# A change to a kernel

A Trainium2 kernel in raw Bass. Each change is traced through the code before it is run; then its result is given, and at the end why.

## The inputs

From the reference program:

~~~python
D_MODEL = 1024
BATCH = 1
SEQ = 256
DEPTH = 2
GROUP_WIDTH = D_MODEL // 2
D_MIX = 3 * GROUP_WIDTH
ATTN_HEADS = 4
ATTN_HEAD_DIM = GROUP_WIDTH // (2 * ATTN_HEADS)
Q_BLOCK = 128
SSD_HEAD_DIM = 64
SSD_HEADS = GROUP_WIDTH // SSD_HEAD_DIM
SSD_GROUPS = 2
SSD_STATE = 128
SSD_CONV = 4
SSD_CHUNK = 128
SSD_XBC = GROUP_WIDTH + 2 * SSD_GROUPS * SSD_STATE
SC_WIDTH = GROUP_WIDTH
SC_CONV = 3
D_FF = 2816
N_EXPERTS = 8
TOP_K = 2
D_FF_EXPERT = 3584
MOE_BLOCK = 256
EPS = 1e-6
QK_WIDTH = ATTN_HEADS * 2 * ATTN_HEAD_DIM
IN_WIDTHS = (QK_WIDTH, QK_WIDTH, ATTN_HEADS * 2 * ATTN_HEAD_DIM,
             GROUP_WIDTH, SSD_XBC, SSD_HEADS,
             SC_WIDTH, SC_WIDTH, SC_WIDTH)
IN_COLS = sum(IN_WIDTHS)
IN_SPLITS = tuple(int(v) for v in np.cumsum(IN_WIDTHS)[:-1])
kernel_name = 'hymba_style_diffattn_ssd_shortconv_moe'
~~~

The reference program's inputs, by name, type and shape:

~~~text
x: float32 [1, 256, 1024]
c: float32 [1, 1024]
w_mod: float32 [2, 1024, 6144]
b_mod: float32 [2, 6144]
norm_mix_pre: float32 [2, 1024]
norm_mix_post: float32 [2, 1024]
norm_ffn_pre: float32 [2, 1024]
norm_ffn_post: float32 [2, 1024]
w_in: float32 [2, 1024, 4616]
w_out: float32 [2, 1536, 1024]
lambda_qk: float32 [2, 4, 64]
attn_subln: float32 [2, 128]
ssd_conv_w: float32 [2, 4, 1024]
ssd_conv_b: float32 [2, 1024]
ssd_dt_bias: float32 [2, 8]
ssd_a_log: float32 [2, 8]
ssd_d: float32 [2, 8]
ssd_norm: float32 [2, 512]
sconv_w: float32 [2, 3, 512]
ffn_w1: float32 [1, 1024, 2816]
ffn_w3: float32 [1, 1024, 2816]
ffn_w2: float32 [1, 2816, 1024]
moe_router: float32 [1, 1024, 8]
moe_w1: float32 [1, 8, 1024, 3584]
moe_w3: float32 [1, 8, 1024, 3584]
moe_w2: float32 [1, 8, 3584, 1024]
~~~

## The kernel

This version passes the check below. Parts that the changes do not touch are left out, as marked.

~~~python
import math
from contextlib import ExitStack
import concourse.bass as bass
from concourse import mybir
ALU = mybir.AluOpType
ACT = mybir.ActivationFunctionType
AX = mybir.AxisListType
F32 = mybir.dt.float32
F32R = mybir.dt.float32r
I32 = mybir.dt.int32
U32 = mybir.dt.uint32
P = 128
EPS = 1e-6
NEG = -1e30
D = 1024
SEQ = 256
DEPTH = 2
GW = D // 2
HEADS = 4
HD = GW // (2 * HEADS)
SH, SP_, SG, SN = 8, 64, 2, 128
# ... lines 22 to 26 left out
KT = D // P
TT = SEQ // P
NM = 6 * KT
# ... lines 30 to 33 left out
SLOT = 2048
RING = 6
# ... lines 36 to 44 left out
NCOL = len(COL_RANK) + EXTRA
SMALL = 64
NSMALL = 4
NOTHER = NE - 2 - NSMALL
# ... lines 49 to 57 stand in the diff
NOUT = len(OUTS)
TOKEN_MAJOR = ("v", "z")
WOUT_ORDER = [4, 5, 0, 1, 2, 3]
MIX_STEP = [1, 2, 3, 3, 4, 4]
# ... lines 62 to 90 left out
    16: [("attnorm", 0), ("sconv_split", 1)],
    17: [("zy", 0), ("attmix", 0), ("ssdnorm", 0)],
}
WITHIN = {0: [("ssdn", 0), ("tile", 8)], 1: [("tile", 9)], 2: [("ssdT", 0), ("tile", 10)], 3: [("tile", 11)]}
# ... lines 95 to 105 stand in the diff
        small += [("S", "w1", c, 0), ("S", "w1", c, 1), ("S", "w3", c, 0), ("S", "w3", c, 1)]
        if c:
            small += [("S", "w2", c - 1, 0), ("S", "w2", c - 1, 1)]
    small += [("S", "w2", NSMALL * NCH - 1, 0), ("S", "w2", NSMALL * NCH - 1, 1)]
    slots = []
    for ch in range(NCH):
        behind = [3, 1 if ch == 0 else 3, 6, 6, 3, 3] if ch < NCH - 1 else [6, 6, 6, 6, 2, 0]
        for (kind, half), n in zip([("w1", 0), ("w1", 1), ("w3", 0), ("w3", 1), ("w2", 0), ("w2", 1)], behind):
            slots.append(("B", kind, ch, half))
            slots += small[:n]
            del small[:n]
    assert not small and len(slots) == G_SLOTS
    return slots
GROUP = group()
AT = {slot: g for g, slot in enumerate(GROUP)}
LAST_C = NSMALL * NCH - 1
def steps_at(*steps):
    table = {}
    for g, step in steps:
        table.setdefault(min(g, G_SLOTS - 1), []).append(step)
# ... lines 126 to 150 left out
GROUP_DVE = steps_at(*[(AT["S", "w3", c, 1] + lag(c), ("add", c)) for c in CS],
# ... lines 152 to 154 left out
                     *[(AT["B", "w2", ch, 1] + 2, ("bsum", ch)) for ch in BS],
                     (14, ("gates", 0)), (50, ("back", 0)),
                     (s_at(PLACES_C - 2) + 2, ("select", 0)), (AT["S", "w3", PLACES_C + 1, 0], ("places", 0)),
# ... lines 158 to 163 stand in the diff
    def split(l=0):
# ... lines 165 to 187 stand in the diff
            for name, j in names:
                s.append(("mod",) + tiles[j] if name == "tile" else (name, l, j))
        for i in range(NOUT):
            if i == 0:
                for _ in range(1 if l else LEAD - 1):
                    split()
            s.append(("out", l, i))
            steps(BESIDE.get(i, []))
# ... lines 196 to 204 stand in the diff
        for n in range(len(WOUT_ORDER)):
            if n == 5:
                s.append(("grow", l, 0))
                if l:
                    s.append(("grow", l, 1))
# ... lines 210 to 226 stand in the diff
                    if step[1] not in range(NQ):
                        continue
                    if step == ("down", NQ - 1):
                        s.append(("grow", l, 1))
                        s.append(("modfin", 1, 0))
                    s.append((step[0], l, step[1]))
# ... lines 233 to 247 stand in the diff
WIDE = ["pre_mix", "post_mix", "pre_ffn", "post_ffn"]
RMS_OF = dict(pre_mix=D, ssd=GW // SG, attn=2 * HD, post_mix=D, pre_ffn=D, post_ffn=D)
def lam_init(layer):
    return 0.8 - 0.6 * math.exp(-0.3 * layer)
def build(nc, x, c, w_mod, b_mod, norm_mix_pre, norm_mix_post, norm_ffn_pre, norm_ffn_post,
# ... lines 253 to 255 left out
    def k_rows(w, k0, nk, col, n):
        return w.rearrange("(t p) n -> p t n", p=P)[:, k0:k0 + nk, col:col + n]
    def out_slot(l, i):
        kind, half = OUTS[i]
# ... lines 260 to 265 stand in the diff
               "up": lambda l, q: k_rows(ffn_w1[0], 0, KT, q * 256, 256),
               "gate": lambda l, q: k_rows(ffn_w3[0], 0, KT, q * 256, 256),
               "down": lambda l, q: k_rows(ffn_w2[0], 2 * q, 2, 0, D)}
    staged_src = [of_step[name](l, i) for name, l, i in SCHED if name in of_step]
    ND = len(staged_src)
    staged_at = {step: k for k, step in enumerate(one for one in SCHED if one[0] in of_step)}
    stream = []
# ... lines 273 to 282 stand in the diff
            n_st += 1
    NS = len(stream)
    stream_of = [n for n, (kind, _, _) in enumerate(stream) if kind == "split"]
    stream_of_mod = [n for n, (kind, _, _) in enumerate(stream) if kind == "mod"]
    stream_of_pe = [n for n, (kind, _, _) in enumerate(stream) if kind == "pemod"]
    assert n_st == ND and all(kind == "split" for kind, _, _ in stream[-RING:])
# ... lines 289 to 294 left out
    assert len(JOB) == JOB_SLOTS and JOB_SLOTS % RING == 0 and JOB_SLOTS % JSTAGES == 0
    def slot_of(kind, ch):
        return JOB.index((kind, ch, 1))
# ... lines 298 to 300 left out
    def job_source(e, kind, ch, half):
        if kind == "w2":
            return w2_v[bass.ds(e, 1), :, ch * 4 + half * 2:ch * 4 + half * 2 + 2, :].rearrange("e p t n -> (e p) t n")
        v = w1_v if kind == "w1" else w3_v
        return v[bass.ds(e, 1), :, half * 4:half * 4 + 4, ch * FCH:(ch + 1) * FCH].rearrange("e p t n -> (e p) t n")
    with ExitStack() as ctx:
        def sb(name, shape, dt=F32, stack=ctx):
            return stack.enter_context(nc.sbuf_tensor(name, shape, dt))
        def sem(name):
            return ctx.enter_context(nc.semaphore(name))
        with ExitStack() as loading:
            ring = sb("weight_ring", [P, RING, SLOT], F32, loading)
        ring_lo = sb("lo_ring", [P, RING, SLOT], F32R)
        st_hi = [sb(f"stage_hi{i}", [P, SLOT], F32R) for i in range(STAGES)]
        x_tok = sb("x_tok", [P, TT, D])
        xn = sb("xn", [P, TT, D])
# ... lines 317 to 319 left out
        with ExitStack() as routing:
            h_tok = sb("h_tok", [P, TT, D], F32, routing)
        y_back = sb("y_back", [P, TT, 2, D])
# ... lines 323 to 328 left out
        gate_row = sb("gate_row", [P, D])
        gate_last = sb("gate_last", [P, D])
        modc = sb("modc", [P, DEPTH, NM])
# ... lines 332 to 338 stand in the diff
        ones = sb("ones", [P, P])
        upper = sb("upper", [P, P])
        strict = sb("strict", [P, P])
# ... lines 342 to 346 left out
        small = sb("small", [P, 3, DEPTH * SH])
        with ExitStack() as opening:
            lamq = sb("lamq", [P, DEPTH, 4, HD], F32, opening)
        sa = sb("sa", [P, FCH // P, 2 * SMALL], F32R)
        lamp = sb("lamp", [P, DEPTH, 2, HD])
        ident_r = sb("ident_r", [P, P], F32R)
        mask_r = sb("mask_r", [P, P], F32R)
        lams = sb("lams", [P, DEPTH, 2])
        lame = sb("lame", [P, DEPTH, 2])
        nlam = sb("nlam", [P, DEPTH])
        aexp = sb("aexp", [P, DEPTH * SH])
        wdt = sb("wdt", [P, DEPTH, KT, SH])
        wrt = sb("wrt", [P, KT, NE])
        sumsq = sb("sumsq", [P, DEPTH * len(RMS), 8])
        msq = sb("msq", [P, DEPTH * len(RMS), 8])
        rstd = sb("rstd", [P, DEPTH * len(RMS), 8])
# ... lines 363 to 394 left out
        ptT = m("ptT", [P, 2, SEQ])
        dtr, dta, dte_, dtu, dtl, dtz, dtv, dA, acum, nacum = (m(n, [P, TT, SH]) for n in (
            "dtr", "dta", "dte", "dtu", "dtl", "dtz", "dtv", "dA", "acum", "nacum"))
# ... lines 398 to 403 stand in the diff
        gate_ffn = m("gate_ffn", [P, D])
        f_silu = m("f_silu", [P, 2, SEQ])
        f_act = m("f_act", [P, 2, SEQ])
# ... lines 407 to 411 left out
        y_moe = m("y_moe", [P, TT, D])
# ... lines 413 to 418 left out
        y_e = m("y_e", [P, D])
        xg = m("xg", [P, D])
# ... lines 421 to 451 left out
        njf = m("njf", [P, 1])
        h_rows = nc.dram_tensor("tokens", (SEQ, D), F32, kind="Internal").ap()
        y_rows = nc.dram_tensor("moe_rows", ((NCOL + 1) * P, D), F32, kind="Internal").ap()
# ... lines 455 to 467 stand in the diff
            return (0, 1, 4, 5)[g] if (l, s) == (1, 0) else 4 + g
        def grow_bank(l, i):
            return 4 if i == 0 else 6 if l else 0
# ... lines 471 to 476 left out
        def ahead_landed(job):
            return 0 if isinstance(job, int) else job * (16 * JOB_SLOTS // RING) + 16 * G_SLOTS // RING
# ... lines 479 to 487 left out
        landed = [sem(f"weights_landed{i}") for i in range(RING)]
# ... lines 489 to 492 left out
        macc_ready = sem("macc_ready")
        mcol_done = sem("mcol_done")
        pe_mod_done = sem("pe_mod_done")
        x_landed = sem("x_landed")
        par_landed = sem("par_landed")
        wdt_landed = [sem("wdt_landed%d" % l) for l in range(DEPTH)]
# ... lines 499 to 606 left out
        def rq(l, name):
            return l * len(RMS) + RMS.index(name)
        def block_of(l, name, t):
            return TT * (len(WIDE) * l + WIDE.index(name)) + t + 1
        def col(tile, row):
            return pcol[:, tile * P + row:tile * P + row + 1]
        def cols(tile, row, n):
            return pcol[:, tile * P + row:tile * P + row + n]
        ROW_BMOD = 8
# ... lines 616 to 618 left out
        DT_BIAS, A_LOG, D_SKIP = range(3)
        NOUT_Z = OUTS.index(("z", 1)) + 1
        NOUT_V = OUTS.index(("v", 1)) + 1
        NOUT_GB = OUTS.index(("gb", 1)) + 1
        @block.sync
# ... lines 624 to 630 stand in the diff
                    sp.wait_ge({"mod": macc_ready, "pemod": pe_mod_done, "split": st_used}[kind], i + 1)
                sp.dma_start(ring[:, n % RING, :].rearrange("p (a b) -> p a b", a=src.shape[1]),
                             src).then_inc(landed[n % RING], 16)
            def load_expert(job, e):
                for i, (kind, ch, half) in enumerate(JOB):
                    s = (NS + i) % RING
                    sp.wait_ge(st_used, ahead(job) + (ND + i - RING + 1))
                    src = job_source(e, kind, ch, half)
                    sp.dma_start(ring[:, s, :].rearrange("p (a b) -> p a b", a=src.shape[1]),
# ... lines 640 to 643 left out
            for g, (who, kind, ch, half) in enumerate(GROUP):
                s = (GN + g) % RING
                sp.wait_ge(st_used, GD + g - RING + 1)
                src = job_source(big if who == "B" else smalls[ch // NCH], kind, ch % NCH, half)
                sp.dma_start(ring[:, s, :].rearrange("p (a b) -> p a b", a=src.shape[1]),
# ... lines 649 to 653 left out
            for t in range(TT):
                sp.wait_ge(x_ready, TT * (2 * DEPTH - 1) + t + 1)
# ... lines 656 to 658 left out
        def _(pool):
            nc.gpsimd.memset(ones[:], 1.0)
# ... lines 661 to 667 left out
            nc.gpsimd.affine_select(out=upper[:], in_=ones[:], compare_op=ALU.is_ge, fill=0.0,
                                    base=0, pattern=[[1, P]], channel_multiplier=-1)
            nc.gpsimd.affine_select(out=strict[:], in_=ones[:], compare_op=ALU.is_gt, fill=0.0,
# ... lines 671 to 687 left out
            def serve_blocks(l, name):
                r = rq(l, name)
                for t in range(TT):
                    pool.wait_ge(xs_ready, block_of(l, name, t))
                    nc.gpsimd.tensor_scalar(msq[:, r, t:t + 1], sumsq[:, r, t:t + 1], 1.0 / D, EPS, ALU.mult, ALU.add)
# ... lines 693 to 696 left out
            for name, l, i in SCHED:
# ... lines 698 to 751 left out
            serve_blocks(DEPTH - 1, "post_ffn")
        @block.scalar
        def _(act):
            act.wait_ge(c_landed, 16)
            nc.scalar.activation(c_act[:], c_raw[:], ACT.Silu).then_inc(c_ready, 1)
            act.wait_ge(zeroed, 1)
            loads = [(0, ROW_BMOD, b_mod.rearrange("l (t p) -> (l t) p", p=P)),
# ... lines 759 to 769 left out
            for i, v in enumerate((ssd_dt_bias, ssd_a_log, ssd_d)):
# ... lines 771 to 773 left out
            def narrow_loads():
                for l in range(DEPTH):
                    act.dma_start(wdt[:, l], k_rows(w_in[l], 0, KT, OFF["dt"], SH)).then_inc(wdt_landed[l], 16)
                act.dma_start(wrt[:], k_rows(moe_router[0], 0, KT, 0, NE)).then_inc(wrt_landed, 16)
# ... lines 778 to 780 left out
            def squares(l, name, parts, scratch):
                r = rq(l, name)
                for i, a in enumerate(parts):
# ... lines 784 to 790 left out
            def copy_projection(l, i):
                kind, half = OUTS[i]
                if kind in TOKEN_MAJOR and not half:
# ... lines 794 to 806 left out
            for name, l, i in SCHED:
                if name == "split":
                    n, k = stream_of[n_split], n_split
                    act.wait_ge(landed[n % RING], 16 * (n // RING + 1))
                    if k >= STAGES:
                        act.wait_ge(st_used, k - STAGES + 1)
                    nc.scalar.copy(st_hi[k % STAGES][:], ring[:, n % RING, :]).then_inc(hi_ready, 1)
# ... lines 814 to 851 left out
                elif name == "dec_exp":
                    act.wait_ge(row_done, 2 * l + i + 1)
                    for h in range(SH):
                        last = nc.scalar.activation(decay[:, h, :], pair(4)[:, h * P:(h + 1) * P], ACT.Exp,
                                                    bias=nacum[:, i, h:h + 1])
# ... lines 857 to 868 left out
                elif name == "exp":
                    n = P * (i % TT + 1)
                    act.wait_ge(sm_ready, NU * l + i + 1)
                    for m in range(2):
                        nc.scalar.activation(e_sb[:, i % 2, m, 0:n], s_sb[:, i % 2, m, 0:n], ACT.Exp,
                                             bias=nb[:, i % 2, m:m + 1], scale=-1.0,
# ... lines 875 to 910 left out
                elif name == "post":
                    for t in range(TT):
                        if t == 0:
                            act.wait_ge(y_first, 2 * l + i + 1)
                        else:
                            act.wait_ge(st_used, through("down", l, NQ - 1) if i else through("wout", l, len(WOUT_ORDER) - 1))
# ... lines 917 to 939 left out
            def split_of(job, i):
                n = NS + i
                act.wait_ge(landed[n % RING], ahead_landed(job) + 16 * (n // RING + 1))
                act.wait_ge(st_used, ahead(job) + (ND + i - JSTAGES + 1))
                for part in map(columns, range(2)):
                    nc.scalar.copy(jst_hi[i % JSTAGES][:, part], ring[:, n % RING, part]).then_inc(hi_ready, 1)
# ... lines 946 to 958 left out
            def expert(job, first):
# ... lines 960 to 969 left out
                if not first:
# ... lines 971 to 973 left out
                if not first:
# ... lines 975 to 978 left out
                for ch in range(1, NCH + 1):
# ... lines 980 to 982 left out
                    if first and ch == NCH - 1:
# ... lines 984 to 992 left out
                    else:
                        transposed(ch - 1)
                        if first:
# ... lines 996 to 1001 left out
            for g in range(G_SLOTS):
                n = GN + g
                act.wait_ge(landed[n % RING], 16 * (n // RING + 1))
                act.wait_ge(st_used, GD + g - JSTAGES + 1)
                for part in map(columns, range(2)):
                    nc.scalar.copy(jst_hi[g % JSTAGES][:, part], ring[:, n % RING, part]).then_inc(hi_ready, 1)
                for step, c in GROUP_ACT.get(g, ()):
# ... lines 1009 to 1063 left out
            for t in range(TT):
                act.wait_ge(ysub_done, t + 1)
                square_block(DEPTH - 1, "post_ffn", t, y_moe[:, t, :], y_back[:, :, 0, :])
        @block.vector
        def _(dve):
# ... lines 1069 to 1075 left out
            def norm(l, s):
                n = 2 * l + s
                split_too = (l, s) != (1, 1)
                for g in range(5):
                    if g < 4:
                        dve.wait_ge(xnT_ready, 4 * n + g + 1)
                        for j in range(2):
                            kt = 2 * g + j
                            nc.vector.tensor_scalar(hT[:, kt, :], ps[:, norm_bank(l, s, g), j * SEQ:(j + 1) * SEQ],
                                                    acol[:, l, s, kt:kt + 1], modc[:, l, 3 * KT * s + kt:3 * KT * s + kt + 1],
# ... lines 1086 to 1113 left out
            n_split = n_macc = 0
            dve.wait_ge(c_ready, 1)
            for name, l, i in SCHED:
                if name == "split":
# ... lines 1118 to 1120 left out
                        dve.wait_ge(st_used, k - STAGES + 1)
                    nc.vector.tensor_tensor(ring_lo[:, n % RING, :], ring[:, n % RING, :], raw(st_hi[k % STAGES][:]),
                                            ALU.subtract).then_inc(lo_ready, 1)
# ... lines 1124 to 1151 stand in the diff
                        if a <= o + KT < b:
                            nc.vector.scalar_tensor_tensor(out=acol[:, l, s], in0=modc[:, l, o + KT:o + 2 * KT], scalar=1.0,
                                                           in1=cols(1, GAIN[pre] + KT * l, KT), op0=ALU.add, op1=ALU.mult)
                        if a <= o + 2 * KT < b:
                            nc.vector.tensor_tensor(gcol[:, l, s], modc[:, l, o + 2 * KT:o + 3 * KT],
                                                    cols(1, GAIN[post] + KT * l, KT), ALU.mult)
# ... lines 1158 to 1160 left out
                elif name == "norm":
                    norm(l, i)
                elif name == "params":
# ... lines 1164 to 1169 stand in the diff
                    nc.vector.tensor_reduce(lams[:], lamp[:], AX.X, ALU.add).then_inc(lam_s, 1)
                    dve.wait_ge(lam_e, 1)
                    nc.vector.tensor_tensor(nlam[:], lame[:, :, 1], lame[:, :, 0], ALU.subtract)
                    nc.vector.drain()
                    for ll in range(DEPTH):
                        nc.vector.tensor_scalar(nlam[:, ll:ll + 1], nlam[:, ll:ll + 1], -lam_init(ll), None, ALU.add)
                        nc.vector.tensor_scalar(subc[:, ll:ll + 1], col(2, ROW_AS + ll), 1.0 - lam_init(ll), None, ALU.mult)
# ... lines 1177 to 1196 left out
                elif name == "dt_sp":
                    dve.wait_ge(dt_mm, l + 1)
                    bias = small[:, DT_BIAS, SH * l:SH * (l + 1)].unsqueeze(1).to_broadcast([P, TT, SH])
                    nc.vector.tensor_tensor(dtr[:], ps[:, SSDB, DTC:DTC + TT * SH].rearrange("p (t h) -> p t h", t=TT),
                                            bias, ALU.add)
# ... lines 1202 to 1273 left out
                elif name == "sconv":
                    two = slice(2 * i, 2 * i + 2)
                    dve.wait_ge(proj_out, NOUT * l + OUTS.index(("gb", i)) + 1)
# ... lines 1277 to 1536 left out
            def expert(job, first):
# ... lines 1538 to 1547 left out
                for i in range(2 if first else 0, 4):
                    split(i)
                for ch in range(1, NCH + 1):
# ... lines 1551 to 1558 left out
                    if ch == 3 and not first:
                        dve.wait_ge(xg_landed, job * 16)
                        places(job + 1)
                    if first and ch == NCH - 1:
                        gathered_small(1, SGATE)
                        gathered_big(2, xb_hi, xb_lo)
                    if ch < NCH:
                        split(o + 2)
                        split(o + 3)
                        if ch == 1 and not first:
# ... lines 1569 to 1572 left out
                        if first and ch == 1:
                            ranks()
                        if first and ch == 2:
                            more_jobs()
                        if first and ch == 3:
                            places_by_column()
                        if first and ch == 4:
                            select_group()
                    else:
                        transposed(ch - 1)
                        if first:
# ... lines 1584 to 1589 left out
            for g in range(G_SLOTS):
                n = GN + g
                for part, count in zip(map(columns, range(2)), parts_of(JOB_SLOTS + g)):
                    dve.wait_ge(hi_ready, count)
                    nc.vector.tensor_tensor(ring_lo[:, n % RING, part], ring[:, n % RING, part],
                                            raw(jst_hi[g % JSTAGES][:, part]), ALU.subtract).then_inc(lo_ready, 1)
                for step, c in GROUP_DVE.get(g, ()):
# ... lines 1597 to 1626 left out
                    elif step == "bsum":
                        for n_half, t in enumerate(half_order(c)):
# ... lines 1629 to 1664 left out
            dve.wait_ge(grow_ready, 2 * DEPTH)
            gated(0, y_moe[:, 0, :], gate_last)
            to_tokens(1)
            added(DEPTH - 1, "post_ffn", 0)
            gated(1, y_moe[:, 1, :], gate_last)
            added(DEPTH - 1, "post_ffn", 1)
        @block.tensor
        def _(pe):
            used = [0]
            def weights(l, name, i):
# ... lines 1675 to 1678 left out
                return [s.rearrange("p (a b) -> p a b", a=a)
                        for s in (st_hi[k % STAGES][:], ring_lo[:, stream_of[k] % RING, :])]
            mm = nc.tensor.matmul
            def product(dst, left, right, start, stop):
                (lh, ll), (rh, rl) = left, right
                mm(dst, lh, rh, start=start, stop=False)
                mm(dst, lh, rl, start=False, stop=False)
                return mm(dst, ll, rh, start=False, stop=stop)
# ... lines 1687 to 1695 left out
            def blocks_last(by_block):
                pairs = [(t, k) for k in range(2) for t in range(TT)]
                return sorted(pairs) if by_block else pairs
# ... lines 1699 to 1736 stand in the diff
                    elif l:
                        pe.wait_ge(grow_ready, 2)
                    for t in range(TT):
# ... lines 1740 to 1744 left out
                        for g in range(4):
                            for j in range(2):
                                kt = 2 * g + j
                                last = nc.tensor.transpose(
                                    ps[:, norm_bank(l, i, g), j * SEQ + t * P:j * SEQ + (t + 1) * P],
# ... lines 1750 to 1755 stand in the diff
                        keep_busy(2 if n == 2 else 1, (12, 6, 6)[n])
                elif name == "out":
                    kind, half = OUTS[i]
                    n = NOUT * l + i
                    if kind in TOKEN_MAJOR:
                        if half == 0 and n:
                            pe.wait_ge(proj_out, n)
                        wh, wl = weights(l, name, i)
                        for t in range(TT):
                            for k in range(4):
                                kt = 4 * half + k
                                s = slice(t * P, (t + 1) * P)
                                last = product(ps[:, t, :], (h_hi[:, kt, s], h_lo[:, kt, s]), (wh[:, k, :], wl[:, k, :]),
                                               kt == 0, kt == KT - 1)
# ... lines 1770 to 1782 left out
                elif name == "dt":
                    pe.wait_ge(wdt_landed[l], 16)
                    for t in range(TT):
                        for k in range(KT):
                            last = mm(ps[:, SSDB, DTC + SH * t:DTC + SH * (t + 1)], hT[:, k, t * P:(t + 1) * P], wdt[:, l, k, :],
                                      start=(k == 0), stop=(k == KT - 1))
                    last.then_inc(dt_mm, 1)
                elif name == "cum":
                    pe.wait_ge(dt_ready, l + 1)
                    for t in range(TT):
                        mm(ps[:, SSDB, ACC + SH * t:ACC + SH * (t + 1)], upper[:], dA[:, t, :], start=True, stop=True)
                    mm(ps[:, SSDB, ALC:ALC + SH], ones[:], dA[:, 0, :], start=True, stop=True).then_inc(cum_done, 1)
# ... lines 1795 to 1803 left out
                elif name == "decay":
# ... lines 1805 to 1810 left out
                    for b in range(2):
                        mm(ps[:, 4 + b, :], ident_r[:], mask_r[:].unsqueeze(1).to_broadcast([P, 4, P]), start=True, stop=False)
                        for h in range(4):
                            mm(ps[:, 4 + b, h * P:(h + 1) * P], dA[:, i, 4 * b + h:4 * b + h + 1].to_broadcast([P, P]),
                               upper[:], start=False, stop=(h == 3))
                    for g in range(SG):
                        last = mm(ps[:, SSDB, CBC + g * P:CBC + (g + 1) * P], convT[:, 4 + g, i * P:(i + 1) * P],
                                  convT[:, 6 + g, i * P:(i + 1) * P], start=True, stop=True)
                    last.then_inc(row_done, 1)
                elif name == "ssd":
                    pe.wait_ge(mt_ready, 2 * l + i + 1)
                    for h in range(SH):
                        mm(ps[:, 4, h * SP_:(h + 1) * SP_], decay[:, h, :], xdt[:, i, h * SP_:(h + 1) * SP_],
                           start=True, stop=True)
                    for g in range(SG):
                        w = slice(g * 256, (g + 1) * 256)
                        if i == 0:
                            last = mm(ps[:, 5, w], b_tok[:, g, :], xdte[:, w], start=True, stop=True)
                        else:
                            last = mm(ps[:, 5, w], convT[:, 6 + g, P:2 * P], prev[:, w], start=True, stop=True)
# ... lines 1831 to 1838 left out
                elif name == "sc":
                    h, t = i // TT, i % TT
                    n = P * (t + 1)
                    if i % (NU // 2) == 0:
                        pe.wait_ge(proj_out, NOUT * l + OUTS.index(("k", i // (NU // 2))) + 1)
                    if NU * l + i >= 1:
                        pe.wait_ge(sm_ready, NU * l + i)
                    for m in range(2):
# ... lines 1847 to 1849 left out
                        last = mm(ps[:, 6, m * SEQ:m * SEQ + n], qT[o, h, t * P:(t + 1) * P], kT[o, h, 0:n],
# ... lines 1851 to 1857 left out
                elif name == "pv":
# ... lines 1859 to 1864 left out
                    for k in range(t + 1):
                        last = mm(ps[:, 7, 256:384], ptT[:, i % 2, k * P:(k + 1) * P], v_tok[:, k, h * P:(h + 1) * P],
# ... lines 1867 to 1874 left out
                elif name == "grow":
# ... lines 1876 to 1878 left out
                    elif l == 0:
                        pe.wait_ge(mod_ready, FIN_AT[0, 3])
                        pe.wait_ge(f_ac, NQ)
                    else:
                        pe.wait_ge(mod_ready, FIN_AT[1, 1])
                    for j in range(KT):
                        last = mm(pair(grow_bank(l, i))[:, j * P:(j + 1) * P], gcol[:, l, i, j:j + 1].to_broadcast([P, P]),
                                  ident[:], start=True, stop=True)
                    last.then_inc(grow_done, 1)
                elif name == "wout":
# ... lines 1889 to 1894 left out
                    for t, k in sorted(blocks_last(True), reverse=True) if i == 0 else blocks_last(i == 5):
                        if i == 0 and (t, k) == (0, 1):
                            pe.wait_ge(proj_out, NOUT * (l + 1))
                        for half in range(2):
                            s = slice(half * 512, (half + 1) * 512)
                            last = product(ps[:, 2 * t + half, :], mix_parts(2 * r + k, t), (wh[:, k, s], wl[:, k, s]),
# ... lines 1901 to 1917 left out
                elif name == "down":
                    wh, wl = weights(l, name, i)
                    pe.wait_ge(f_l, i + 1)
                    for t, k in blocks_last(i == NQ - 1):
# ... lines 1922 to 1929 left out
            for k in range(KT):
                if k % 2 == 0:
                    pe.wait_ge(hT_ready, 4 * (2 * DEPTH - 1) + k // 2 + 1)
# ... lines 1933 to 1948 left out
            mm(ps[:, RB, 32:40], ones[:], msk[:, 1, :], start=False, stop=True).then_inc(pos_done, 1)
# ... lines 1950 to 1960 left out
            def gather_big(j):
                for g in range(2):
                    for k in range(4):
                        kt = 4 * g + k
# ... lines 1965 to 1968 left out
            def gather(job, banks=XB):
                pe.wait_ge(xg_landed, job * 16)
                for g in range(2):
                    for k in range(4):
                        kt = 4 * g + k
# ... lines 1974 to 1977 left out
            for g in range(2):
                for k in range(4):
                    kt = 4 * g + k
# ... lines 1981 to 1989 left out
            def expert(job, first=False):
# ... lines 1991 to 2005 left out
                for ch in range(NCH + 1):
                    if ch < NCH:
                        for b, kind in ((UPB, "w1"), (GATEB, "w3")):
                            if ch:
                                pe.wait_ge(m_sl if b == UPB else m_ac, job * NCH + ch)
                            for kh in range(2):
                                (wh, wl), parts = job_weights(kind)
                                for k in range(4):
                                    if k % 2 == 0:
                                        pe.wait_ge(lo_ready, parts[k // 2])
                                    kt = 4 * kh + k
# ... lines 2017 to 2050 left out
            for g, (who, kind, c, h) in enumerate(GROUP):
# ... lines 2052 to 2057 left out
                if who == "B" and kind != "w2":
                    if c and h == 0:
                        pe.wait_ge(b_out, TT * c)
                    for t, (x_hi, x_lo) in enumerate(((xe_hi, xe_lo), (xb_hi, xb_lo))):
                        for k in range(4):
                            if t == 0 and k % 2 == 0:
                                pe.wait_ge(lo_ready, parts[k // 2])
                            kt = 4 * h + k
# ... lines 2066 to 2080 left out
                elif kind != "w2":
# ... lines 2082 to 2093 left out
                    for k in range(4):
                        if k % 2 == 0:
                            pe.wait_ge(lo_ready, parts[k // 2])
                        kt = 4 * h + k
# ... lines 2098 to 2163 left out
def kernel(**inputs):
# ... lines 2165 to 2170 left out
    for name in _INS:
        a = _np.ascontiguousarray(inputs[name])
        arrays[f"in_{name}_dram"] = a
        args.append(nc.dram_tensor(f"in_{name}_dram", a.shape, _mybir.dt.from_np(a.dtype), kind="ExternalInput").ap())
    for i, (shape, dtype) in enumerate(_OUTS):
        dt = _mybir.dt.from_np(_np.dtype(dtype))
        args.append(nc.dram_tensor(f"out_{i}_dram", shape, dt, kind="ExternalOutput").ap())
# ... lines 2178 to 2180 left out
~~~

## The check

Each version is built for the chip and then run in the instruction-level simulator with its race detector on. The run must end, and the outputs must be finite and agree with the reference within bounds. A version can fail by a data race, a semaphore race, a deadlock, NaN or inf, wrong values, a read of memory that it has not written, or a refusal by the build. The simulator fills memory that was never written with NaN and refuses most reads of bytes that still belong to an earlier tile.

## Change 1, to the kernel above

~~~diff
--- before.py
+++ after.py
@@ -49,9 +49,10 @@
 LOOP_MIN, LOOP_MAX = 1 + NOTHER, 1 + NOTHER + EXTRA
 G_SLOTS = (1 + NSMALL) * JOB_SLOTS
 NQ = FF // 256
-NMOD = NM // 2
-FIRST_MOD = 2 * KT // 2
-PE_MODS = (1, 3, 5)
+PARTS = 4
+NMOD = 6 * PARTS
+FIRST_MOD = 2 * PARTS
+PE_MODS = (1, 4)
 OUTS = [("xbc", 0), ("xbc", 1), ("xbc", 2), ("xbc", 3), ("q", 0), ("k", 0), ("v", 0), ("v", 1),
         ("q", 1), ("k", 1), ("gc", 0), ("u", 0), ("gb", 0), ("gc", 1), ("u", 1), ("gb", 1),
         ("z", 0), ("z", 1)]
@@ -95,11 +96,12 @@
 TILES = {"mix0": [(0, i) for i in range(8, 20)],
          "ffn": [(0, i) for i in range(20, 24)] + [(1, i) for i in range(15)],
          "mix1": [(1, i) for i in range(15, 24)]}
-LATE = TILES["mix0"][8:]
-SUM_AT = [6, 8, 9, 10, 11, 12, 13, 14, 16]
-LATE_SUM_AT = [2, 3, 4, 4]
-FINS = {(0, 0): (0, 8), (0, 1): (8, 16), (0, 2): (16, 20), (0, 3): (20, 24),
-        (1, 0): (0, 15), (1, 1): (15, 24)}
+LATE = (0, 4)
+SUM_AT = {0: {11: [(2, 0)], 12: [(2, 1)], 14: [(3, 0)], 15: [(3, 1)]},
+          1: {7: [(3, 0)], 8: [(3, 1)], 11: [(4, 0)], 12: [(4, 1)], 16: [(5, 0), (5, 1)]}}
+LATE_SUM_AT = 4
+FINS = {(0, 0): (0, 2), (0, 1): (2, 4), (0, 2): (4, 5), (0, 3): (5, 6),
+        (1, 0): (0, 3), (1, 1): (3, 6)}
 def group():
     small = []
     for c in range(NSMALL * NCH):
@@ -158,6 +160,8 @@
                      (G_SLOTS, ("next", 0)))
 def by_pe(l, i):
     return l == 0 and i in PE_MODS
+def starts(l, i):
+    return not any(not by_pe(l, m) for m in range(i - i % PARTS, i))
 def schedule():
     s = []
     staged = [DEPTH * (NOUT + len(WOUT_ORDER)) + 3 * NQ]
@@ -165,23 +169,25 @@
         if staged[0]:
             staged[0] -= 1
             s.append(("split", l, 0))
+    def sums(l, v):
+        s.extend([("modcol", l, 2 * v), ("modcol", l, 2 * v + 1)])
     def mods(l, a, b):
         for i in range(a, b):
-            if by_pe(l, i):
-                continue
-            s.append(("mod", l, i))
-            if by_pe(l, i + 1):
-                s.append(("pemod", l, i + 1))
-            s.append(("modcol", l, i))
-    mods(0, 0, FIRST_MOD // 2)
+            s.append(("pemod" if by_pe(l, i) else "mod", l, i))
+    mods(0, 0, PARTS)
     s.append(("xn", 0, 0))
-    mods(0, FIRST_MOD // 2, FIRST_MOD)
+    sums(0, 0)
+    mods(0, PARTS, FIRST_MOD - 1)
     s.append(("params", 0, 0))
+    mods(0, FIRST_MOD - 1, FIRST_MOD)
+    s.append(("xnT", 0, 0))
+    sums(0, 1)
     split()
     s.append(("modfin", 0, 0))
     for l in range(DEPTH):
         if l:
             s.append(("xn", l, 0))
+            s.append(("xnT", l, 0))
         s.append(("norm", l, 0))
         tiles = TILES["mix%d" % l]
         def steps(names):
@@ -196,9 +202,9 @@
             split(l)
             if l == 0 and i == 0:
                 s.append(("lam", 0, 0))
-            s.extend(("modcol",) + tiles[m] for m, at in enumerate(SUM_AT) if at == i and (l or m < 8))
+            s.extend(("modcol", l, 2 * v + half) for v, half in SUM_AT[l].get(i, []))
             steps(BEHIND.get(i, []))
-            if i == SUM_AT[8 if l else 7]:
+            if i == max(SUM_AT[l]):
                 s.append(("modfin", l, 1))
             if l and i == 14:
                 steps([("tile", 8)])
@@ -210,17 +216,19 @@
             s.append(("wout", l, n))
             if n < len(WOUT_ORDER) - 1:
                 split(l)
-            if l == 0:
-                s.extend(("modcol",) + tiles[8 + m] for m, at in enumerate(LATE_SUM_AT) if at == n)
+            if l == 0 and n == LATE_SUM_AT:
+                sums(*LATE)
             steps(one for one in WITHIN.get(n, []) if one[0] != "tile" or l == 0)
         if l == 0:
             s.append(("modfin", l, 2))
         s.append(("post", l, 0))
         s.append(("xn", l, 1))
+        s.append(("xnT", l, 1))
         s.append(("norm", l, 1))
         split(l)
         if l == 0:
             tiles = TILES["ffn"]
+            whole = [tiles[m][0:1] + (tiles[m][1] // PARTS,) for m in range(PARTS - 1, len(tiles), PARTS)]
             made = summed = 0
             for q in range(NQ + 1):
                 for step in (("up", q), ("gate", q), ("down", q - 1)):
@@ -233,15 +241,16 @@
                     if step != ("down", NQ - 1):
                         split(l)
                     done = 3 * q + ("up", "gate", "down").index(step[0])
-                    if summed < made and done >= min(5 * summed // 3 + 3, 3 * NQ - 1):
-                        s.append(("modcol",) + tiles[summed])
+                    if summed < 2 * len(whole) and done >= 5 * (PARTS * (summed // 2) + PARTS - 1) // 3 + 3 + summed % 2:
+                        v = whole[summed // 2]
+                        s.append(("modcol", v[0], 2 * v[1] + summed % 2))
                         summed += 1
-                        if tiles[summed - 1] == (0, NMOD - 1):
+                        if summed == 2:
                             s.append(("modfin", 0, 3))
                     if made < len(tiles) and done >= 5 * made // 3:
                         s.append(("mod",) + tiles[made])
                         made += 1
-            assert summed == len(tiles)
+            assert summed == 2 * len(whole) and made == len(tiles)
             s.append(("post", l, 1))
     return s
 RMS = ["pre_mix", "ssd", "attn", "post_mix", "pre_ffn", "post_ffn"]
@@ -260,6 +269,8 @@
         if kind in TOKEN_MAJOR:
             return k_rows(w_in[l], half * 4, 4, OFF[kind], 512)
         return k_rows(w_in[l], 0, KT, OFF[kind] + 256 * half, 256)
+    def mod_tile(l, i):
+        return k_rows(w_mod[l], KT // PARTS * (i % PARTS), KT // PARTS, D * (i // PARTS), D)
     SCHED = schedule()
     of_step = {"out": out_slot,
                "wout": lambda l, n: k_rows(w_out[l], 2 * WOUT_ORDER[n], 2, 0, D),
@@ -273,10 +284,10 @@
     n_mod = n_pe = n_st = 0
     for name, l, i in SCHED:
         if name == "mod":
-            stream.append(("mod", n_mod, k_rows(w_mod[l], 0, KT, i * 256, 256)))
+            stream.append(("mod", n_mod, mod_tile(l, i)))
             n_mod += 1
         elif name == "pemod":
-            stream.append(("pemod", n_pe, k_rows(w_mod[l], 0, KT, i * 256, 256)))
+            stream.append(("pemod", n_pe, mod_tile(l, i)))
             n_pe += 1
         elif name == "split":
             stream.append(("split", n_st, staged_src[n_st]))
@@ -332,7 +343,6 @@
         acol = sb("acol", [P, DEPTH, 2, KT])
         gcol = sb("gcol", [P, DEPTH, 2, KT])
         subc = sb("subc", [P, DEPTH])
-        macc = sb("macc", [P, 2, 256])
         c_raw = sb("c_raw", [P, KT])
         c_act = sb("c_act", [P, KT])
         ident = sb("ident", [P, P])
@@ -398,6 +408,7 @@
         dsub, dend, eacum = (m(n, [P, SH]) for n in ("dsub", "dend", "eacum"))
         nb, es, er = (m(n, [P, 2, 2]) for n in ("nb", "es", "er"))
         lr = m("lr", [P, 2])
+        macc = [gate_last, m("macc", [P, D])]
         mixer.close()
         dense = ExitStack()
         m = lambda name, shape, dt=F32: sb(name, shape, dt, dense)
@@ -455,13 +466,18 @@
         ps = ctx.enter_context(nc.psum_tensor("ps", [P, 8, 512], F32))
         def pair(b):
             return ps[:, b:b + 2, :].rearrange("p b n -> p (b n)")
-        def mod_bank(l, i):
-            if (l, i) in LATE:
+        def mod_bank(l, v):
+            if (l, v) == LATE:
                 return 6
-            return 3 if l and (l, i) in TILES["ffn"] else 2
+            return 3 if l and v < FINS[1, 0][1] else 2
         mod_order = [(l, i) for name, l, i in SCHED if name == "modcol"]
-        assert mod_order == [(l, i) for name, l, i in SCHED if name == "mod"]
+        assert mod_order == [(l, i) for l in range(DEPTH) for i in range(12)]
+        mod_tiles = [(l, i) for name, l, i in SCHED if name == "mod"]
+        def whole_vector(n):
+            l, v = n // 6, n % 6
+            return 1 + max(k for k, (ll, i) in enumerate(mod_tiles) if (ll, i // PARTS) == (l, v))
         FIN_AT = {fin: n + 1 for n, fin in enumerate((l, i) for name, l, i in SCHED if name == "modfin")}
+        PEMOD = 2 * NM
         SSDB = 3
         DTC, ACC, ALC, CBC = 0, 16, 32, 256
         def norm_bank(l, s, g):
@@ -624,7 +640,7 @@
         def _(sp):
             sp.dma_start(c_raw[:], c.rearrange("b (t p) -> p (b t)", p=P), allow_slow_non_contiguous=True).then_inc(c_landed, 16)
             for n, (_, _, src) in enumerate(stream):
-                if n == 2:
+                if n == 3:
                     sp.dma_start(x_tok[:], x.rearrange("b (t p) d -> p (b t) d", p=P)).then_inc(x_landed, 16)
                 if n >= RING:
                     kind, i, _ = stream[n - RING]
@@ -1124,28 +1140,28 @@
                     n_split += 1
                 elif name == "mod":
                     n = stream_of_mod[n_macc]
+                    vector = 6 * l + i // PARTS
                     dve.wait_ge(landed[n % RING], 16 * (n // RING + 1))
-                    if n_macc >= 2:
-                        dve.wait_ge(mcol_done, n_macc - 1)
-                    w = ring[:, n % RING, :].rearrange("p (k n) -> p k n", k=KT)
-                    acc = macc[:, n_macc % 2, :]
-                    for k in range(KT):
-                        if k:
+                    if i % PARTS == 0 and vector >= 2:
+                        dve.wait_ge(mcol_done, 2 * (vector - 1))
+                    w = ring[:, n % RING, :].rearrange("p (k n) -> p k n", k=KT // PARTS)
+                    acc = macc[vector % 2][:]
+                    for k in range(KT // PARTS):
+                        kt = KT // PARTS * (i % PARTS) + k
+                        if k or not starts(l, i):
                             nc.vector.drain()
-                            nc.vector.scalar_tensor_tensor(out=acc, in0=w[:, k, :], scalar=c_act[:, k:k + 1], in1=acc,
+                            nc.vector.scalar_tensor_tensor(out=acc, in0=w[:, k, :], scalar=c_act[:, kt:kt + 1], in1=acc,
                                                            op0=ALU.mult, op1=ALU.add)
                         else:
-                            nc.vector.tensor_scalar(acc, w[:, k, :], c_act[:, k:k + 1], None, ALU.mult)
+                            nc.vector.tensor_scalar(acc, w[:, k, :], c_act[:, kt:kt + 1], None, ALU.mult)
                     nc.vector.drain().then_inc(macc_ready, 1)
                     n_macc += 1
                 elif name == "modfin":
                     first, end = FINS[l, i]
-                    a, b = 2 * first, 2 * end
-                    dve.wait_ge(mcol_done, mod_order.index((l, end - 1)) + 1)
-                    if (l, i) == (0, 0):
-                        dve.wait_ge(pe_mod_done, len(stream_of_pe))
-                    nc.vector.tensor_tensor(modc[:, l, a:b], ps[:, mod_bank(l, first), a:b],
-                                            cols(0, ROW_BMOD + NM * l + a, b - a), ALU.add)
+                    a, b = KT * first, KT * end
+                    dve.wait_ge(mcol_done, 12 * l + 2 * end)
+                    bias = modc[:, 0, a:b] if (l, i) == (0, 0) else cols(0, ROW_BMOD + NM * l + a, b - a)
+                    nc.vector.tensor_tensor(modc[:, l, a:b], ps[:, mod_bank(l, first), a:b], bias, ALU.add)
                     nc.vector.drain()
                     for s, (pre, post) in enumerate((("pre_mix", "post_mix"), ("pre_ffn", "post_ffn"))):
                         o = 3 * KT * s
@@ -1164,6 +1180,9 @@
                     dve.wait_ge(parT, 1)
                     nc.vector.tensor_copy(pcol[:], ps[:, SSDB, 0:3 * P])
                     nc.vector.drain().then_inc(pars, 1)
+                    dve.wait_ge(pe_mod_done, len(PE_MODS))
+                    nc.vector.tensor_tensor(modc[:, 0, 0:2 * KT], ps[:, mod_bank(0, 0), PEMOD:PEMOD + 2 * KT],
+                                            cols(0, ROW_BMOD, 2 * KT), ALU.add)
                 elif name == "lam":
                     nc.vector.tensor_tensor(lamp[:], lamq[:, :, 0::2, :], lamq[:, :, 1::2, :], ALU.mult)
                     nc.vector.drain()
@@ -1699,38 +1718,40 @@
             def keep_busy(bank, n):
                 for _ in range(n):
                     mm(ps[:, bank, :], ident_r[:], mask_r[:].unsqueeze(1).to_broadcast([P, 4, P]), start=True, stop=True)
-            n_mcol = n_pemod = 0
+            n_pemod = 0
             for name, l, i in SCHED:
                 if name == "pemod":
                     n = stream_of_pe[n_pemod]
                     n_pemod += 1
                     pe.wait_ge(c_ready, 1)
                     pe.wait_ge(landed[n % RING], 16 * (n // RING + 1))
-                    w = ring[:, n % RING, :].rearrange("p (k n) -> p k n", k=KT)
-                    for j in range(2):
-                        for k in range(KT):
-                            last = mm(ps[:, mod_bank(l, i), 2 * i + j:2 * i + j + 1], w[:, k, j * P:(j + 1) * P],
-                                      c_act[:, k:k + 1], start=(k == 0), stop=(k == KT - 1))
+                    w = ring[:, n % RING, :].rearrange("p (k n) -> p k n", k=KT // PARTS)
+                    o = KT * (i // PARTS)
+                    for j in range(KT):
+                        for k in range(KT // PARTS):
+                            kt = KT // PARTS * (i % PARTS) + k
+                            last = mm(ps[:, mod_bank(l, i // PARTS), PEMOD + o + j:PEMOD + o + j + 1], w[:, k, j * P:(j + 1) * P],
+                                      c_act[:, kt:kt + 1], start=(k == 0), stop=(k == KT // PARTS - 1))
                     last.then_inc(pe_mod_done, 1)
                 elif name == "modcol":
-                    if (l, i) == TILES["mix0"][0]:
+                    v = i // 2
+                    if (l, i) == (0, 2 * FINS[0, 1][0]):
                         pe.wait_ge(mod_ready, 1)
-                    if (l, i) == TILES["ffn"][0]:
+                    if (l, i) == (0, 2 * FINS[0, 3][0]):
                         pe.wait_ge(x_ready, TT)
-                    if (l, i) in LATE:
+                    if (l, v) == LATE:
                         pe.wait_ge(mixl_ready, 4 * l + 3)
-                    n_mcol += 1
-                    pe.wait_ge(macc_ready, n_mcol)
-                    for j in range(2):
-                        last = mm(ps[:, mod_bank(l, i), 2 * i + j:2 * i + j + 1],
-                                  macc[:, (n_mcol - 1) % 2, j * P:(j + 1) * P], ones[:, 0:1], start=True, stop=True)
+                    pe.wait_ge(macc_ready, whole_vector(6 * l + v))
+                    for j in range(4 * (i % 2), 4 * (i % 2) + 4):
+                        last = mm(ps[:, mod_bank(l, v), KT * v + j:KT * v + j + 1],
+                                  macc[(6 * l + v) % 2][:, j * P:(j + 1) * P], ones[:, 0:1], start=True, stop=True)
                     last.then_inc(mcol_done, 1)
                 elif name == "params":
                     pe.wait_ge(par_landed, 14 * 16)
                     for j in range(3):
                         last = nc.tensor.transpose(ps[:, SSDB, j * P:(j + 1) * P], praw[:, j, :], ident[:])
                     last.then_inc(parT, 1)
-                elif name == "norm":
+                elif name == "xnT":
                     n = 2 * l + i
                     if i == 1:
                         pe.wait_ge(grow_ready, 4 if l else 1)
@@ -1750,6 +1771,8 @@
                                     xn[:, t, kt * P:(kt + 1) * P], ident[:])
                             if t == TT - 1:
                                 last.then_inc(xnT_ready, 1)
+                elif name == "norm":
+                    n = 2 * l + i
                     if n == 0:
                         pe.wait_ge(keep_ready, 1)
                     if n < 3:
~~~

### Trace

**Step 1, hunks.**
- Constants: PARTS=4, NMOD=24, FIRST_MOD=8, PE_MODS=(1,4).
- LATE, SUM_AT and FINS now go by vector (six per layer), and LATE_SUM_AT is one wout step.
- `starts` is new. The opening schedule is rebuilt, and `xnT` is split from `norm`.
- The out, wout and ffn placements of `modcol` change.
- `mod_tile` is a [P,2,1024] source, used by the stream.
- `macc` becomes `[gate_last, m("macc",[P,D])]`, the second in the mixer stack.
- `mod_bank` goes by vector. `whole_vector` and `PEMOD=96` are new.
- The x load moves to n==3.
- DVE: `mod`, `modfin` and `params` change.
- PE: `pemod`, `modcol` and `xnT` change.

**Step 2, tile shape and arithmetic.** `k_rows(w_mod[l], 2*(i%4), 2, D*(i//4), D)` gives 2×1024 = 2048 = SLOT. DVE views the slot as k=2 and uses `kt = 2*(i%4)+k`, the row block that was loaded. For i=6 that is kt 4,5 of vector 1. `modcol` contracts partitions with `ones` and puts piece j in column 8v+j. PE reads pieces 0..3 for even i and 4..7 for odd i. The columns cover 0..47, as `modc` needs.

**Step 3, who starts an accumulator?** Tile 0 has an empty range, so it starts. Tile 2 sees tile 0 and adds. Tile 5 sees only tile 4, which PE makes, so `starts(0,5)` is true. Tile 6 adds. In layer 1, tiles 0, 4, 8 and so on start. Each add is preceded by `nc.vector.drain()`, including the first add of a continuing tile. No unwritten or stale accumulator is read.

**Step 4, the PE share.** Tile 1 supplies kt 2,3 of vector 0 to columns 96..103. Tile 4 supplies kt 0,1 of vector 1 to columns 104..111. Each column is a closed two-matmul group, start at k=0 and stop at k=1. Could a later start destroy it? The Trainium skill's PSUM page says first_mm clears bits over the bank and leaves the data, so closed columns survive. DVE `params` adds 96:112 to the bias into `modc[:,0,0:16]`, and `modfin` (0,0) adds columns 0:16 to that. The kt blocks 0,2..7 for vector 0 and all eight for vector 1 match up; vector 0's kt 0,1 come from tile 0. Only one input is PSUM. `pcol` was drained before its read. Between the write of `modc` and its re-read lie mod 7 and its drains.

**Step 5, bank 2 at the opening.** Does PE write bank 2 while DVE `params` reads it? PE order is pemod 1, sums 0, pemod 4, params (bank 3), xnT (banks 4..7), sums 1. DVE waits `pe_mod_done` 2. Sums 1 wait `whole_vector(1)`: mod tiles 0,2,3,5,6,7 give 6. The sixth `macc_ready` comes from mod 7's drain, queued after the params read, so the read is complete. Then modcol (0,4) waits `mod_ready` 1, after modfin has read. Both sides are closed.

**Step 6, macc reuse.** Vector v waits `mcol_done >= 2*(v-1)` at its first tile. For v=2 that is 2, so vector 0 is consumed. For v=5 it is 8 (vectors 0..3), and for v=11 it is 20 (vectors 0..9). Vector 1 starts at tile 5 without a wait and needs none. PE waits `whole_vector(v)`, the count through the vector's last tile.

**Step 7, ffn placement.** `whole` comes from m=3,7,11,15: (0,5),(1,0),(1,1),(1,2). Sums fall at done 8,9,14,15,21,22,28,29. Tiles are made at 5m//3: index 3 at 5, 7 at 11, 11 at 18, 15 at 25. Index 8 (vector 7) comes at 13 and needs 12 sums, the last at 9. Index 12 at 20 needs 14, reached at 15. Index 16 at 26 needs 16, reached at 22. Index 18 comes at 30, and NQ=11 gives steps to 35. The assert holds. `modfin` (1,0) wants 18, and 12+6 exist before the last down.

**Step 8, the mixers.** BEHIND is partly unseen. The old sums bounded BEHIND's tiles: tile 3 by out 10, tile 7 by out 14. New sums for vector 2 at 11 and vector 3 at 14 follow these. WITHIN puts 8..11 at wout 0..3, and late sums come after wout 4. For layer 1, tile 0 is placed by 6 (summed at 7), tile 4 by 11 (summed at 11), tile 8 at 14 (summed at 16). The sums precede `steps(BEHIND)` of the same i, as before the change, so the old bounds hold. The modcol order is 0..11 per layer, so that assert holds. Every wait names work earlier in SCHED, so no cycle appears.

**Step 9, banks and fins.** (0,4) writes bank 6 after `mixl_ready` 3, and modfin (0,2) reads columns 32:40 there after 10 sums. (0,5) writes bank 2 after `x_ready` 2, and the next sums go to bank 3, so modfin (0,3) meets no PE write in bank 2 from sums. Layer 1 vectors 0..2 use bank 3 with one fin; vectors 3..5 use bank 2 with one fin. Modfin (0,1) moves from out 14 to 15, still before wout 0 writes banks 2 and 3. The wait in wout's head is left out, so that order cannot be closed here.

**Step 10, ring.** The opening stream is mod, pemod, mod, mod, pemod, mod, mod, mod. Load 6 waits `macc_ready` 1, load 7 waits `pe_mod_done` 1, load 8 waits `macc_ready` 2. The total stays 48, so ND and NS are unchanged. The x load at n==3 comes before any wait of sync.

**Step 11, macc memory.** `gate_last` serves even vectors. Vector 10 is summed by out 12 of layer 1, and grow (1,1) waits `FIN_AT[1,1]`, which needs all 24 sums. A visible use before that is absent. The odd buffer is the last allocation before `mixer.close()`. Do dense tensors, alive while vectors 5 and 7 accumulate, overlap it? Dense restarts at the mixer's base. Its visible members are gate_ffn 4096, f_silu 2048 and f_act 2048 bytes, with a few lines unseen. The mixer holds some thirty visible lines of tensors before this one, so macc should lie above dense. This is likely but not provable from the printed sizes. The routed-expert tensors come after all mods. Persistent space falls by 2048 bytes and the mixer grows by 4096; a total cannot be formed.

**Step 12, xnT split.** xnT (0,0) depends on xn and ident, not on modulation, and writes banks 4..7. DVE's norm reads them later through `xnT_ready`. Elsewhere xnT directly precedes norm, so PE order is as before. `n` is set again in the norm branch. Keep-busy in the norm branch stays in bank 1, or bank 2 for n=2, before layer 1's bank 2 sums.

**Step 13, weighing.** No certain fault was found. The riskiest new access is the odd `macc` in mixer space during the ffn, resting on its place as the last mixer allocation. The new bank 2 read in params is closed by `pe.wait_ge(macc_ready, whole_vector(6 * l + v))`. The forecast is a pass; the residual risk is a race by overlap with dense, or with an unseen wout wait.

Verdict before the run: it passes the check (chance of passing: 81 in 100).

### Result

The version passed the check. It also gave the right result on a Trainium2 chip.

## Why change 1 passed

A near version read memory that it had not written, or went out of bounds:

~~~text
RuntimeError: Attempt to read data for sbuf tensor macc (id: 94) accessed memory that's uninitialized
~~~

From that version to this one:

~~~diff
--- before.py
+++ after.py
@@ -161,4 +161,6 @@
 def by_pe(l, i):
     return l == 0 and i in PE_MODS
+def starts(l, i):
+    return not any(not by_pe(l, m) for m in range(i - i % PARTS, i))
 def schedule():
     s = []
@@ -1147,10 +1149,10 @@
                     for k in range(KT // PARTS):
                         kt = KT // PARTS * (i % PARTS) + k
-                        if kt:
+                        if k or not starts(l, i):
                             nc.vector.drain()
                             nc.vector.scalar_tensor_tensor(out=acc, in0=w[:, k, :], scalar=c_act[:, kt:kt + 1], in1=acc,
                                                            op0=ALU.mult, op1=ALU.add)
                         else:
-                            nc.vector.tensor_scalar(acc, w[:, k, :], c_act[:, 0:1], None, ALU.mult)
+                            nc.vector.tensor_scalar(acc, w[:, k, :], c_act[:, kt:kt + 1], None, ALU.mult)
                     nc.vector.drain().then_inc(macc_ready, 1)
                     n_macc += 1
~~~

The fragile place is the first write of the odd accumulator, `macc[1]`. `PE_MODS = (1, 4)` gives tile 4, the first of vector 1, to TensorE, so VectorE first touches that buffer at tile 5. There `i % PARTS` is 1, and `kt` is 2 when `k` is 0.

The near version tested `if kt:`. It therefore took `scalar_tensor_tensor` with `in1=acc` on bytes nobody had written. The message names the tensor `macc`, the one allocated by `m("macc", [P, D])`. Tile 5 as the reading instruction is likely, since the message gives no instruction.

This version asks `if k or not starts(l, i)`. For tile 5 the only earlier tile of the vector is 4, which `by_pe` claims. `starts` is thus true, and `tensor_scalar` overwrites `acc`.

The scalar changed too: `c_act[:, kt:kt + 1]` multiplies row block 2 by its own factor, where `c_act[:, 0:1]` would have used block 0's. The omitted blocks 0 and 1 arrive through `PEMOD` columns 104 to 111, added in `params` and `modfin`.

The rule, from code and message: where the accumulator is not zeroed first, the first VectorE tile of a vector must overwrite, whichever tile that is.

The trace in hindsight. Step 3 decided it: `starts(0,5)` is true, so tile 5 overwrites.

Step 4 is false in "The kt blocks 0,2..7 for vector 0": VectorE supplies 0, 1, 4 to 7 and TensorE 2 and 3, all eight. Step 11 is false in "some thirty visible lines": only a handful of mixer allocations are printed; most are left out. It also names only vectors 5 and 7 as odd ones in the ffn; tiles 12 to 14 of layer 1, part of vector 9, accumulate there too and must survive until tile 15.

Steps 8, 9 and 11 rested on left-out placements, a wout wait and a guessed layout. The simulator pass shows no fault from them there, and the chip run gave right results.

To carry over. When tiles of one accumulated sum are divided between engines, find the first tile each accumulator's own engine handles. Check that it overwrites rather than adds, with the scalar for its own row block.
